# A change to a kernel

A Trainium2 kernel in raw Bass. Each change is traced through the code before it is run; then its result is given, and at the end why.

## The inputs

From the reference program:

~~~python
D_MODEL = 1024
BATCH = 1
SEQ = 256
DEPTH = 2
N_MIXERS = 2
HEAD_DIM = 64
N_HEADS = D_MODEL // HEAD_DIM
ATTN_WIDTH = N_HEADS * HEAD_DIM
ROPE_THETA = 10000.0
NORM_EPS = 1e-6
NSA_KV_HEADS = 2
NSA_GROUP = N_HEADS // NSA_KV_HEADS
NSA_KV_WIDTH = NSA_KV_HEADS * HEAD_DIM
NSA_BRANCHES = 3
CMP_LEN = 32
CMP_STRIDE = 16
CMP_HIDDEN = 256
SLC_LEN = 64
SLC_TOP = 16
WIN_LEN = 512
NSA_IN = ATTN_WIDTH + 6 * NSA_KV_WIDTH + ATTN_WIDTH + NSA_BRANCHES * N_HEADS
SLC_Q_BLOCK = 32
WIN_Q_BLOCK = 128
DIL_PATTERNS = ((128, 1), (512, 4), (2048, 16))
DIL_GROUP_HEADS = (N_HEADS - 2 * (N_HEADS // 3), N_HEADS // 3, N_HEADS // 3)
DIL_IN = 4 * ATTN_WIDTH
DIL_Q_BLOCK = 32
DEPTH_2 = 1
CONV_A_WIDTH = 512
CONV_A_K = 3
DN_HEADS = 8
DN_DK = 128
DN_DV = 128
DN_CONV_K = 5
CHUNK = 64
DN_QK = DN_HEADS * DN_DK
DN_VW = DN_HEADS * DN_DV
N_BRANCH = 2
D_FF = 2816
N_MOD = 9
EPS = 1e-6
IN_COLS = sum(SPLIT_SIZES)
SPLIT_OFFSETS = tuple(int(v) for v in np.cumsum(SPLIT_SIZES)[:-1])
def setup_inputs(seed=0):
    out = dict(first_inputs(seed))
    for name, value in second_inputs(seed + 1).items():
        if name != "x":
            out[name + "_2"] = value
    return out
def setup_inputs(seed=0):
    import zlib
    import numpy as np
    out = dict(_drawn_inputs(seed))
    spreads = {}
    factors = {'norm_g': 3.882,
     'ada_b': 3.415,
     'nsa_pe_k': 8.0,
     'nsa_pe_v': 7.076,
     'nsa_ck_w1': 3.04,
     'nsa_ck_w2': 2.987,
     'norm_ffn1_2': 5.51,
     'norm_mix_2': 2.919,
     'a_log_fwd_2': 2.958,
     'dn_norm_2': 63.535,
     'norm_ffn2_2': 21.918,
     'norm_final_2': 8.697}
    for name, (base, spread) in spreads.items():
        noise = np.random.default_rng([zlib.crc32(name.encode()), seed]).standard_normal(out[name].shape)
        drawn = base * np.exp(spread * noise) if base else spread * noise
        out[name] = jnp.asarray(drawn.astype(out[name].dtype))
    for name, factor in factors.items():
        out[name] = (out[name] * factor).astype(out[name].dtype)
    return out
~~~

## The kernel

This version passes the check below. Parts that the changes do not touch are left out, as marked.

~~~python
from contextlib import ExitStack
import numpy as np
import concourse.bass as bass
from concourse import mybir
P = 128
T = 256
TT = T // P
D = 1024
KC = D // P
NH, DH = 16, 64
G, HG = 2, 8
SCALE = DH ** -0.5
# ... lines 13 to 17 left out
DN_HEADS, DN_D = 8, 128
# ... lines 19 to 25 left out
ACT = mybir.ActivationFunctionType
AX = mybir.AxisListType.X
CHUNKS = 2
UNIT = 512 * CHUNKS
RING = 6
# ... lines 31 to 36 stand in the diff
BESIDE = (("nsa", 4), ("nsa", 5), ("dil", 6), ("dil", 7))
HP = 4
BEHIND = 20
DIL_MASK = ((0, 6, "window"), (6, 11, 4), (11, 16, 16))
N_LEVELS = 6
HALF = P // 2
def constants():
    p = np.arange(P)
    parts, where, at = [], {}, 0
    def add(name, a):
        nonlocal at
        a = np.asarray(a, np.float32).reshape(P, -1)
        parts.append(a)
# ... lines 50 to 87 left out
ADA_ON_PE = (3,)
class Plan:
    def __init__(self, stages):
        self.units = []
        self.count = {"split": 0, "pe": 0, "ada": 0}
        self.outputs = {}
        self.freers = []
        self.pair, self.prev, last = [], [], {}
# ... lines 96 to 98 left out
        for kind, key, lots, freers in stages:
            first = len(self.units)
            consumer = {"ada": "ada", "pe": "pe", "gemm": "split", "ada_mix": None, "beside": None}[kind]
            for i, dmas in enumerate(lots):
                if kind == "ada_mix":
                    consumer = "pe" if key[i] in ADA_ON_PE else "ada"
                elif kind == "beside":
                    consumer = "ada" if key[i][0] == "ada" else "split"
                slot = len(self.units) % RING
                self.slot_total[slot] += 16 * len(dmas)
                self.arrive.append(self.slot_total[slot])
                self.units.append((dmas, consumer, self.count[consumer]))
                self.count[consumer] += 1
            units = list(range(first, len(self.units)))
            if kind == "ada":
                for u in units:
                    self.ada_at[u] = key[1]
            if kind == "ada_mix":
                for n in range(4):
                    self.outputs["ada", n] = (None, [u for u, m in zip(units, key) if m == n])
                self.ada_at.update((u, n) for u, n in zip(units, key) if n not in ADA_ON_PE)
            elif kind == "beside":
                for name in dict.fromkeys(key):
                    mine = [u for u, m in zip(units, key) if m == name]
                    self.outputs[name] = (None if name[0] == "ada" else len(self.freers), mine)
                    if name[0] == "ada":
                        self.ada_at.update((u, name[1]) for u in mine)
                    else:
                        self.add_output(name, freers, last)
            elif kind == "gemm":
                self.outputs[key] = (len(self.freers), units)
                self.add_output(key, freers, last)
# ... lines 131 to 146 left out
    def add_output(self, key, freers, last):
        pair = 3 if key in BESIDE else (1 + sum(p < 2 for p in self.pair)) % 2
        self.freers.append(freers)
        self.pair.append(pair)
        self.prev.append(last.get(pair))
        last[pair] = len(self.freers) - 1
    def free_count(self, eng, tt, o):
        return sum(eng in f[tt] for f in self.freers[:o + 1])
def column_units(w, width_cols, kc_total, kc=CHUNKS):
    lots = []
    for k0 in range(0, kc_total, kc):
        kn = min(kc, kc_total - k0)
        dmas, at = [], 0
        for ap, c0, cn in w:
            dmas.append((ap[k0 * P:(k0 + kn) * P, c0:c0 + cn].rearrange("(k p) n -> p k n", p=P), kn, width_cols, at, cn))
            at += cn
        lots.append(dmas)
# ... lines 164 to 168 left out
Z_AT = 3 * CONV_A + QKV
BA_AT = Z_AT + DN_HEADS * DN_D
GATE_W = 416
def first_stages(A):
# ... lines 173 to 175 left out
    ada0, ada1 = A["ada_w"][0], A["ada_w"][1]
    w, o, ck, cv = A["nsa_w_in"][0], A["nsa_w_out"][0], A["nsa_ck_w1"][0], A["nsa_cv_w1"][0]
    dw, do = A["dil_w_in"][0], A["dil_w_out"][0]
    a2 = A["w_ada_2"][0]
    def ada(n):
        src = (ada0, ada1, a2)[min(n // 6, 2)]
        c = 512 * (n - 6 * min(n // 6, 2))
        return ("ada", ("ada", n), column_units([(src, c, 512)], 512, KC), None)
    def gemm(stage, j, ap, c, n, freers, kc=KC):
        return ("gemm", (stage, j), column_units([(ap, c, n)], n, kc), freers)
    order = (0, 0, 3, 0, 0, 1, 3, 1, 1, 1, 3, 2, 2, 3, 2, 2)
    lots = {n: iter(ada(n)[2]) for n in range(4)}
    s = [("ada_mix", order, [next(lots[n]) for n in order], None)]
    kw_gates = ("gemm", ("nsa", 3), column_units([(w, 1536, 256), (w, 2816, 48)], 304, KC), both)
    def beside(outputs, adas, lead):
        big = [(key, dmas) for key, ap, c in outputs for dmas in column_units([(ap, c, 512)], 512, KC)]
        small = [(("ada", n), dmas) for n in adas for dmas in ada(n)[2]]
        order = []
        for i, unit in enumerate(big):
            order += [unit] + small[lead * i:lead * (i + 1)]
        return ("beside", [key for key, _ in order], [dmas for _, dmas in order], act)
    s += [gemm("nsa", 2, w, 1024, 512, both), ada(4), kw_gates, ada(5)]
    s += [gemm("nsa", 0, w, 0, 512, both), ada(6), gemm("nsa", 1, w, 512, 512, both), ada(7)]
    s += [("pe", ("cmp", 0), column_units([(ck, 0, 256)], 256, 16, 2 * CHUNKS), None),
          ("pe", ("cmp", 1), column_units([(cv, 0, 256)], 256, 16, 2 * CHUNKS), None)]
    s.append(beside([(("nsa", 4 + j), w, 1792 + 512 * j) for j in range(2)], range(8, 12), 2))
# ... lines 202 to 210 stand in the diff
    dve, act = {0: ("dve",), 1: ("dve",)}, {0: ("act",), 1: ("act",)}
    gated = {0: ("gated",), 1: ("gated",)}
    s = []
    def ffn(name, up, down, adas):
        for j in range(FFN_OUTS):
            s.append(("gemm", (name + "_up", j),
                      column_units([(up, 256 * j, 256), (up, D_FF + 256 * j, 256)], 512, KC), dve))
            if j in adas:
# ... lines 219 to 225 stand in the diff
    both = {0: ("dve", "act"), 1: ("dve", "act")}
    s.append(gemm("ba", 0, w, BA_AT, GATE_W, both))
    for j in range(3):
        s.append(gemm("ca", j, w, CONV_A * j, CONV_A, (act, act, dve)[j]))
# ... lines 230 to 243 stand in the diff
    t += turns("qkv", 12, "act") + turns("prod", 2) + turns("cab", 2, "dve") + turns("v", 4) + turns("grow", 1, "act")
    t += turns("y_b", 4, "dve") + turns("merged", 4, "dve")
    return t + turns("norm4", 4, "dve") + turns("ffn2_h", FFN_OUTS, "dve")
def turns(name, n, reader=None):
    return [(name, b, reader or ("act", "dve")[b % 2]) for b in range(n)]
def left_order(last_block):
    names = [("norm0", 4), ("nsa_o", 4), ("norm1", 4), ("dil_o", 4)]
    if last_block == 2:
        names += [("norm2", 4), ("ffn1_h", FFN_OUTS), ("norm3", 4), ("y_a", 2), ("y_b", 4), ("merged", 4),
# ... lines 253 to 265 left out
def build(nc, A, const_ap, out, last_block=2):
    ctx = ExitStack()
    with ctx:
# ... lines 269 to 285 left out
        ada_acc = sb("ada_acc", [P, SUMS, 512])
        mod_shift = sb("mod_shift", [P, 5, KC])
        mod_tmp = sb("mod_tmp", [P, 4])
# ... lines 289 to 304 left out
        bank = [ctx.enter_context(nc.psum_tensor(f"bank{i}", [P, 512], F32))[:, :] for i in range(8)]
# ... lines 306 to 340 left out
        ada_summed = sem("ada_summed")
        mod_ready = sem("mod_ready")
        dve_chain = sem("dve_chain")
# ... lines 344 to 357 left out
        stages, ada_stage, gemm_stage = first_stages(A)
        if last_block == 2:
            stages += second_stages(A, ada_stage, gemm_stage)
        plan = Plan(stages)
# ... lines 362 to 368 left out
        def turn_count(name, b):
            i = TURN_AT[name, b]
            return sum(e == TURNS[i][2] for n, _, e in TURNS[:i + 1] if n == "norm0" or (n, 0) not in LEFT_AT)
# ... lines 372 to 377 left out
        def stream_to(who, last):
            eng = ENG[who]
            if stream_end[who] is not None:
                last = min(last, stream_end[who])
            while streamed[who] <= last:
                u = streamed[who]
                streamed[who] += 1
                dmas, consumer, v = plan.units[u]
                if consumer == "split":
                    n = dmas[0][1] * dmas[0][2]
                    raw, hi, lo = ring[:, u % RING, 0:n], w_hi[:, v % SPLIT, 0:n], w_lo[:, v % SPLIT, 0:n]
                    if who == "act":
                        await_unit(eng, u)
                        if v >= SPLIT:
                            eng.wait_ge(hi_used, v - SPLIT + 1)
                            e, ordinal = plan.rest_of[plan.split_units[v - SPLIT]]
                            eng.wait_ge(lo_ready[e], ordinal + 1)
                        eng.copy(hi, raw).then_inc(hi_ready, 1)
                    elif who == plan.rest_of[u][0]:
                        eng.wait_ge(hi_ready, v + 1)
                        if v >= SPLIT:
                            eng.wait_ge(parts_used, v - SPLIT + 1)
                        eng.tensor_tensor(lo, raw, hi.bitcast(F32), ALU.subtract).then_inc(lo_ready[who], 1)
                elif consumer == "ada" and who == "dve":
# ... lines 402 to 408 stand in the diff
            v = plan.units[plan.outputs[stage, j][1][-1]][2] + int(more * (KC // 2 // CHUNKS))
            stream_to(who, plan.split_units[min(v, len(plan.split_units) - 1)])
        lefts_used = set()
        def gemm(pe, stage, j, left, ready, n, kc_total=KC):
            for _ in gemm_steps(pe, stage, j, left, ready, n, kc_total):
                pass
# ... lines 415 to 509 left out
        def await_turns_read(eng, name, banks):
# ... lines 511 to 513 left out
            for e in ("dve", "act"):
                last = [b for b in banks if turn_reader(name, b) == e]
                if last:
                    eng.wait_ge(turn_read[e], turn_count(name, last[-1]))
        def ada_step(n, kk):
            dve, link = nc.vector, chain["dve"]
            u = plan.outputs["ada", n][1][kk // CHUNKS]
            acc = ada_acc[:, n % SUMS, :]
            if n >= SUMS and kk == 0 and n - SUMS not in ADA_ON_PE:
                dve.wait_ge(ada_summed, n - SUMS + 1 - sum(a < n - SUMS for a in ADA_ON_PE))
# ... lines 524 to 541 left out
        def ada_beside(n0, i):
            n, kk = n0 + i // 8, i % 8
            ada_step(n, kk)
            if kk % CHUNKS == CHUNKS - 1:
                u = plan.outputs["ada", n][1][kk // CHUNKS]
# ... lines 547 to 559 stand in the diff
                                   start=True, stop=True)
            else:
                for c in range(4):
                    r = 4 * n + c
                    mm = pe.matmul(bank[6][:, c * P:(c + 1) * P], ones, acc[:, c * P:(c + 1) * P],
                                   start=True, stop=False)
                    mm = pe.matmul(bank[6][:, c * P:(c + 1) * P], bias_pick(r), rows[0:120, 2, :],
                                   start=False, stop=True)
            mm.then_inc(ada_summed, 1)
        def ada_direct(pe, n, first, last):
            acc = bank[n][:, 0:16]
            for i, u in enumerate(plan.outputs["ada", n][1]):
                if not first <= i < last:
# ... lines 573 to 584 left out
        def ada_collect_up_to(n):
            while collected[0] < n:
                ada_collect(collected[0])
        def ada_collect(n):
            dve, link = nc.vector, chain["dve"]
# ... lines 590 to 609 stand in the diff
            else:
                row = gate_row[:, layer % 2, 512 * (part % 2):512 * (part % 2) + 512]
                half_ffn = 0.5 if layer in (2, 4) else 1.0
                dve.tensor_scalar(row, bank[6][:, :], half_ffn, None, ALU.mult).then_inc(mod_ready, 1)
        def norm0_pool(pool):
# ... lines 615 to 635 left out
        def norm0_left_dve(dve):
            dve.wait_ge(mod_ready, 4)
# ... lines 638 to 654 left out
        RESIDUALS = ("nsa_out", "dil_out", "ffn1_down", "mix_out", "ffn2_down")
        A_HALF, B_HALF = slice(0, 512), slice(512, D)
        def stat_at(layer, field, tt, gained=False):
            return stat[:, 6 if gained else layer + 1, field, tt:tt + 1]
        def residual_half_dve(dve, layer):
            stage = RESIDUALS[layer]
            for tt in range(TT):
# ... lines 662 to 664 left out
                dve.wait_ge(mod_ready, 6 * layer + 5)
# ... lines 666 to 680 left out
        def residual_tile_dve(dve, layer, tt):
# ... lines 682 to 684 left out
            dve.wait_ge(mod_ready, 6 * layer + 6)
# ... lines 686 to 696 left out
        def square(act, layer, tt, half, gained=False):
# ... lines 698 to 746 left out
        def norm_turn(pe, layer, tt, h):
            name, b = f"norm{layer + 1}", 2 * tt + h
# ... lines 749 to 757 left out
        def shift_left_act(act, layer, tt, h):
            name, b = f"norm{layer + 1}", 2 * tt + h
            act.wait_ge(mod_ready, 6 * layer + 10)
# ... lines 761 to 768 left out
        def split_left_dve(dve, layer, tt, h):
            name, b = f"norm{layer + 1}", 2 * tt + h
# ... lines 771 to 776 left out
        def norm_dve(dve, layer, link):
            last, first = plan.outputs[RESIDUALS[layer], 1][1], plan.outputs[NORMED[layer]][1]
            stream_to("dve", last[-1])
# ... lines 780 to 785 left out
            stream_to("dve", first[1])
            split_left_dve(dve, layer, 1, 0)
            stream_to("dve", first[2])
            split_left_dve(dve, layer, 1, 1)
            stream_to("dve", first[3])
        def norm_act(act, layer):
            last, first = plan.outputs[RESIDUALS[layer], 1][1], plan.outputs[NORMED[layer]][1]
            stream_to("act", last[3])
            square_half_act(act, layer)
            stream_to("act", last[-1])
            square_tile_act(act, layer, 0)
            stream_to("act", first[0])
            shift_left_act(act, layer, 0, 0)
            stream_to("act", first[1])
            shift_left_act(act, layer, 0, 1)
            square_tile_act(act, layer, 1)
            stream_to("act", first[3])
# ... lines 803 to 809 left out
        def into_norm(pe, layer, left, ready, kc_total=KC):
            last = gemm_steps(pe, RESIDUALS[layer], 1, left, ready, 512, kc_total, by_tile=4)
            first = gemm_steps(pe, *NORMED[layer], from_lhs, f"norm{layer + 1}", 512, by_tile=4, hi_first=True)
            tile = 3 * KC
            for _ in range(6 * (kc_total - KC) + tile + TURN_BEHIND[0]):
                next(last)
            norm_turn(pe, layer, 0, 0)
            for _ in last:
# ... lines 818 to 876 left out
        class Attention:
# ... lines 878 to 940 left out
            def dve(self, dve, link, weigh, beside, last_masked, first_half):
                n = len(self.items)
                for p in range(self.steps + 2):
                    if p < self.steps:
                        for i in (2 * p, 2 * p + 1):
                            self.mask(dve, i)
                        dve.wait_ge(self.masked_done, 2 * p + 2)
                        dve.tensor_scalar(self.bias[:, 2 * p:2 * p + 2, :], self.top[:, 2 * p:2 * p + 2, :], -SCALE, None,
                                          ALU.mult).then_inc(self.bias_ready, 1)
                        beside(2 * p)
                        if p == self.steps - 1:
                            last_masked()
                    if 0 <= 2 * p - 1 < n:
                        self.copy_turned(dve, 2 * p - 1)
                    if p == self.steps:
                        first_half()
                    if p < self.steps:
                        beside(2 * p + 1)
                    if p >= 3 and p % 2 == 1:
                        weigh((p - 3) // 2)
# ... lines 961 to 974 left out
            def act(self, act, beside):
                for p in range(self.steps + 1):
# ... lines 977 to 981 left out
                    if p < self.steps:
                        self.exps(act, 2 * p + 1)
                        beside(p)
# ... lines 985 to 1020 left out
        ROPES = [("nsa", 2), ("nsa", 3), ("nsa", 0), ("nsa", 1), ("dil", 0), ("dil", 1), ("dil", 2), ("dil", 3)]
# ... lines 1022 to 1052 left out
        def nsa_dve(dve, link):
# ... lines 1054 to 1086 left out
            stream_end["dve"] = plan.outputs["ada", 7][1][-1]
            rope_parts(dve, ("nsa", 1), lambda tt: gemm_bank("nsa", 1, tt)[:, :], 8)
            stream_end["dve"] = None
            ada_collect_up_to(8)
# ... lines 1091 to 1143 left out
            def weigh(grp):
# ... lines 1145 to 1160 left out
            def first_half():
                dve.wait_ge(o_added, 4)
                gated(0)
            nsa_att.dve(dve, link, weigh, lambda i: ada_beside(8, i), lambda: None, first_half)
            last = nsa_att.groups - 1
            o = nsa_o[:, :, NH - HP:NH, :]
            dve.wait_ge(nsa_att.pv_read, last + 1)
            link(dve.tensor_tensor(o, o, o_part[:, last % 2, :, :, :], ALU.add))
            turned_left_dve(dve, "nsa_o", range(2))
            stream_to("dve", out_units[0])
            dve.wait_ge(o_added, last)
            gated(1)
            stream_to("dve", out_units[2])
            turned_left_dve(dve, "nsa_o", range(2, 4))
            stream_ahead("dve", "nsa_out", 0)
            ada_collect_up_to(12)
        def await_rotation(act, j, tt):
            act.wait_ge(bank_free["dve", tt], plan.free_count("dve", tt, plan.outputs["nsa", j][0]))
        def nsa_act(act):
# ... lines 1180 to 1197 left out
            for j in range(2):
                stream_end["act"] = plan.outputs["ada", 7][1][-1]
# ... lines 1200 to 1210 left out
            stream_to("act", plan.outputs["nsa", 4][1][1])
# ... lines 1212 to 1223 left out
        BESIDE_UNITS = {stage: [u for s, j in BESIDE if s == stage for u in plan.outputs[s, j][1]] for stage in ("nsa", "dil")}
        def beside_act(act, stage, unit, take, z):
            units = BESIDE_UNITS[stage]
            if take:
                take_beside(act, stage, {"nsa": 4, "dil": 6}[stage], z)
            stream_to("act", units[min(unit, len(units) - 1)])
# ... lines 1230 to 1234 left out
        def await_z(dve, stage, half):
# ... lines 1236 to 1238 left out
            for tt in range(TT):
                last = [key for key in BESIDE if key[0] == stage][-1]
                dve.wait_ge(bank_free["act", tt], plan.free_count("act", tt, plan.outputs[last][0]))
# ... lines 1242 to 1251 left out
        def rounded_halves_act(act, name, units, stage, z):
            stream_to("act", units[1])
            turned_left_act(act, name, range(2))
            silu_z_rest(act, stage, z)
            stream_to("act", units[2])
            turned_left_act(act, name, range(2, 4))
            stream_to("act", units[3])
        def nsa_pool(pool):
# ... lines 1260 to 1262 left out
            stream_end["pool"] = plan.outputs["ada", 7][1][-1]
# ... lines 1264 to 1266 left out
            for grp in range(nsa_att.groups - 1):
                stream_to("pool", units[min(grp + 2, len(units) - 1)])
# ... lines 1269 to 1276 left out
            stream_to("pool", units[-1])
# ... lines 1278 to 1293 left out
        def nsa_pe(pe):
            def project(j, n=512):
                gemm(pe, "nsa", j, from_lhs, "norm0", n)
            project(2)
            ada_sum(pe, 4)
            project(3, 304)
            ada_sum(pe, 5)
# ... lines 1301 to 1311 left out
            ada_sum(pe, 6)
            project(1)
            ada_sum(pe, 7)
            for kv in range(2):
                pe.wait_ge(blocks_ready, kv + 1)
                if kv == 0:
                    pe.wait_ge(mod_ready, 8)
# ... lines 1319 to 1349 left out
            pe.wait_ge(mod_ready, 8)
# ... lines 1351 to 1377 left out
            for n in range(8, 12):
                ada_sum(pe, n)
            into_norm(pe, 0, from_lhs, "nsa_o")
        dil = Space(nsa_rope_end)
        dil_q, dil_k, dil_v = [dil.take(TT, NH, DH) for _ in range(3)]
        dil_z = dil.take(TT, D)
        dil_qT, dil_kT = dil.take(KC, T), dil.take(KC, T)
        dil_o = dil.take(TT, NH, DH)
        lse, lse_e = dil.take(TT, NH), dil.take(TT, NH)
        lse_top, lse_sum, alpha_den = [dil.take(TT) for _ in range(3)]
        alpha = dil.take(TT, 3)
# ... lines 1389 to 1391 left out
        def dil_item(h):
            return (lambda tt: dil_qT[head_rows(h), h // 2, tt * P:(tt + 1) * P],
                    lambda: dil_kT[head_rows(h), h // 2, :], dil_mask(h), lambda kt: dil_v[:, kt, h, :])
        dil_att = Attention("dil_att", Space(0), dil.take(4, 3 * P), [dil_item(h) for h in range(NH)])
        lse_shifted, lse_exp = sem("lse_shifted"), sem("lse_exp")
# ... lines 1397 to 1409 stand in the diff
                weight = dil_att.rden[:, grp, :, :].rearrange("p t (h o) -> p t h o", o=1)
                dve.tensor_tensor(dil_o[:, :, HP * grp:HP * (grp + 1), :], dil_att.results(grp),
                                  weight.broadcast_to([P, TT, HP, DH]), ALU.mult).then_inc(dil_att.pv_read, 1)
            def shift_tops():
                tops = dil_att.top.rearrange("p h t -> p t h")
# ... lines 1415 to 1417 left out
            def group_weights():
                dve.wait_ge(dil_att.exp_done, NH)
                dve.wait_ge(lse_exp, 1)
                link(dve.tensor_tensor(lse_e, lse_e, dil_att.den.rearrange("p h t -> p t h"), ALU.mult))
# ... lines 1422 to 1432 left out
            def gated(half):
                await_z(dve, "dil", half)
# ... lines 1435 to 1440 left out
                                                           ALU.mult, ALU.mult)
                ins.then_inc(o_ready, 1)
            out_units = plan.outputs["dil_out", 0][1]
            def first_half():
# ... lines 1445 to 1451 stand in the diff
            gated(1)
# ... lines 1453 to 1458 stand in the diff
                    await_output(act, "dil", j, tt)
                    act.copy(dil_v[:, tt, 8 * (j - 4):8 * (j - 4) + 8, :], gemm_bank("dil", j, tt).rearrange(
                        "p (h d) -> p h d", d=DH)).then_inc(bank_free["act", tt], 1)
                if j == 4:
# ... lines 1463 to 1465 left out
            dil_att.act(act, lambda p: beside_act(act, "dil", p + 2, p == 4, dil_z))
            act.wait_ge(lse_shifted, 1)
            act.activation(lse_e, lse, ACT.Exp, scale=SCALE).then_inc(lse_exp, 1)
            silu_z(act, "dil", dil_z)
            rounded_halves_act(act, "dil_o", plan.outputs["dil_out", 0][1], "dil", dil_z)
        def dil_pool(pool):
            for j, d in enumerate((dil_q, dil_q, dil_k, dil_k)):
                rope_add(pool, ("dil", j), lambda tt: [d[:, tt, 8 * (j % 2):8 * (j % 2) + 8, :]], 8)
            stream_ahead("pool", "dil", 7, 0)
            residual_half_pool(pool, 1)
            rstd_pool(pool, 1)
        def dil_pe(pe):
# ... lines 1478 to 1484 stand in the diff
                if j == 5:
# ... lines 1486 to 1498 stand in the diff
        first_gain, last_gain = dil_z[:, 0, :], gate_row[:, 1, :]
        GAINS = {1: (first_gain, 1, gained), 4: (last_gain, 2, result)}
        silu_done, h_ready = sem("silu_done"), sem("h_ready")
        ffn = Space(0)
        up_a, up_h = ffn.take(2, TT, 256), ffn.take(2, TT, 256)
        assert ffn.at <= UP_AT and UP_AT + 2 * FC * T <= ARENA
# ... lines 1505 to 1515 stand in the diff
                            await_turn(dve, name + "_h", j - 2)
# ... lines 1517 to 1528 stand in the diff
                if j < FFN_OUTS:
                    for tt in range(TT):
                        await_output(act, name + "_up", j, tt)
                        act.activation(up_a[:, j % 2, tt, :], gemm_bank(name + "_up", j, tt)[:, 0:256],
# ... lines 1533 to 1544 stand in the diff
                        pe.wait_ge(bank_free["dve", tt], plan.free_count("dve", tt, o))
                    turn(pe, name + "_h", j - 1, [(up_h[:, (j - 1) % 2, tt, h * P:(h + 1) * P], P, P, h * T + tt * P)
                                                  for h in range(2) for tt in range(TT)])
            gemm(pe, name + "_down", 0, from_up, name + "_h", 512, kc_total=FC)
        def from_up(k, tt):
# ... lines 1550 to 1600 left out
        g_ready, g_summed, g_cum_ready = sem("g_ready"), sem("g_summed"), sem("g_cum_ready")
# ... lines 1602 to 1632 left out
        def stream_part(who, i, unit):
            stream_to(who, plan.outputs[PROJECTIONS[i]][1][unit])
        def mix_dve(dve, link):
# ... lines 1636 to 1678 left out
            dve.tensor_copy(g_off, bank[6][:, 32:48]).then_inc(g_cum_ready, 1)
# ... lines 1680 to 1717 left out
            for b in range(4):
# ... lines 1719 to 1724 left out
                    src = turn_bank("v", b).rearrange("p (h d) -> p h d", h=4)
                ins = dve.tensor_tensor(v_hat[:, tt, hh:hh + 4, :], src,
                                        k_len[:, tt, hh:hh + 4].rearrange("p (h o) -> p h o", o=1).broadcast_to([P, 4, DN_D]),
                                        ALU.mult)
                if turn_reader("v", b) == "dve":
# ... lines 1730 to 1737 stand in the diff
                    s = sig[:, tt, 0, 512 * j:512 * (j + 1)]
                    dve.tensor_tensor(s, s, gemm_bank("a_out", j, tt)[:, :], ALU.mult).then_inc(bank_free["dve", tt], 1)
            delta_dve(dve, link)
            b_units, m_units = plan.outputs["b_out", 0][1], plan.outputs["mix_out", 0][1]
            stream_to("dve", b_units[2])
            turned_left_dve(dve, "y_b", (2, 3))
            dve.wait_ge(d["y"], 2 * DN_HEADS)
            for j in range(2):
# ... lines 1746 to 1754 left out
                stream_to("dve", m_units[2 * j + 1])
# ... lines 1756 to 1760 left out
        def mix_act(act):
# ... lines 1762 to 1782 left out
            for tt in range(TT):
                act.wait_ge(bank_free["dve", tt], plan.free_count("dve", tt, o))
                act.activation(beta[:, tt, :], gemm_bank("ba", 0, tt)[:, 0:16], ACT.Sigmoid)
                act.activation(sig[:, tt, 0, 0:GATE_W - 32], gemm_bank("ba", 0, tt)[:, 32:GATE_W],
# ... lines 1787 to 1820 left out
            for j in range(4):
                at = GATE_W * (j + 1) - 32
                for tt in range(TT):
                    await_output(act, "gate", j, tt)
                    act.activation(sig_all[:, tt, at:at + GATE_W], gemm_bank("gate", j, tt)[:, 0:GATE_W],
# ... lines 1826 to 1829 left out
            stream_to("act", b_units[2])
# ... lines 1831 to 1834 left out
            stream_to("act", m_units[1])
            turned_left_act(act, "merged", (2, 3))
            stream_to("act", m_units[3])
# ... lines 1838 to 1865 left out
        def mix_pe(pe):
# ... lines 1867 to 1873 left out
            for i in range(1, 7):
                steps = gemm_steps(pe, *PROJECTIONS[i], from_lhs, "norm3", GATE_W if i == 6 else 512)
# ... lines 1876 to 1880 left out
            for j in range(3):
                gemm(pe, "ca", j, from_lhs, "norm3", 512)
            pe.wait_ge(g_ready, 1)
            pe.wait_ge(mod_ready, 24)
# ... lines 1885 to 1905 left out
            for tt in range(TT):
                mm = pe.transpose(bank[7][:, T + tt * 16:T + tt * 16 + 16], qk_rows[0:16, tt * P:(tt + 1) * P],
                                  ident[0:16, 0:16])
            mm.then_inc(qk_turned, 1)
            for b in range(2):
# ... lines 1911 to 1928 stand in the diff
            delta_pe(pe)
            pe.wait_ge(d["y"], DN_HEADS)
            pe.wait_ge(d["u_far"], 2 * ROUNDS)
            turn_tokens(pe, "y_b", lambda tt, c: y_b[:, tt, c, :], [0])
            pe.wait_ge(d["o_scaled"], 2 * ROUNDS)
# ... lines 1934 to 2005 left out
            return mm
        def delta_pe(pe):
            for tt in range(TT):
                for e in ("dve", "act"):
# ... lines 2010 to 2016 stand in the diff
                    if r and a == 0:
                        pe.wait_ge(d["o_scaled"], at_lane(r - 1, n))
                    for dr in range(2):
                        c = dr * DN_HEADS + head(r, n, a)
# ... lines 2021 to 2121 left out
        def delta_dve(dve, link):
# ... lines 2123 to 2125 left out
            for r in range(ROUNDS):
# ... lines 2127 to 2201 left out
                for n, L in enumerate(lanes):
                    h = head(r, n)
                    if (r, n) == (ROUNDS - 1, 1):
                        stream_end["dve"] = None
                        stream_to("dve", plan.outputs["b_out", 0][1][0])
# ... lines 2207 to 2218 left out
        def delta_act(act):
            b_units = plan.outputs["b_out", 0][1]
            stream_end["act"] = None
            for r in range(ROUNDS):
# ... lines 2223 to 2255 left out
                for n, L in enumerate(lanes):
# ... lines 2257 to 2263 left out
                    if r == ROUNDS - 1:
                        if n == 0:
                            stream_to("act", b_units[0])
                        else:
                            turned_left_act(act, "y_b", (0, 1))
                            stream_to("act", b_units[1])
        def delta_pool(pool):
            for r in range(ROUNDS):
# ... lines 2272 to 2281 left out
                                           ALU.mult).then_inc(d["level"], 1)
                for n in range(2):
                    h = head(r, n)
                    pool.wait_ge(d["mean"], at_lane(r, n))
                    pool.tensor_tensor(y_r[:, h:h + 2, :], y_ms[:, h:h + 2, :],
# ... lines 2287 to 2293 stand in the diff
            ffn_dve(dve, "ffn2", 4)
            final_dve(dve, link)
        def second_act(act):
            ffn_act(act, "ffn1")
            norm_act(act, 2)
            for i, name in enumerate(("a_log_fwd_2", "a_log_bwd_2", "dt_bias_fwd_2", "dt_bias_bwd_2")):
                act.dma_start(head_row[:, 8 * i:8 * i + 8], A[name][0].partition_broadcast(P)).then_inc(rows_in, 16)
            act.dma_start(dn_gain, A["dn_norm_2"][0].partition_broadcast(P)).then_inc(rows_in, 16)
# ... lines 2302 to 2304 left out
            act.dma_start(last_gain, A["norm_final_2"].partition_broadcast(P)).then_inc(gain_in, 16)
            ffn_act(act, "ffn2")
            final_act(act)
        def second_pool(pool):
            stream_ahead("pool", "ffn1_up", FFN_OUTS - 1, 0)
            residual_half_pool(pool, 2)
            rstd_pool(pool, 2)
            stream_ahead("pool", "ca", 2, 0)
            mix_pool(pool)
# ... lines 2314 to 2320 stand in the diff
            for _ in gemm_steps(pe, "ffn2_down", 1, from_up, "ffn2_h", 512, FC, by_tile=4):
                pass
        def final_dve(dve, link):
            gain, _, result = GAINS[4]
            stream_to("dve", plan.outputs["ffn2_down", 1][1][-1])
# ... lines 2326 to 2331 left out
        def final_act(act):
            _, _, result = GAINS[4]
            last = plan.outputs["ffn2_down", 1][1]
            stream_to("act", last[3])
            square_half_act(act, 4)
            stream_to("act", last[-1])
# ... lines 2338 to 2345 left out
        def _(sp):
            for u, (dmas, consumer, _) in enumerate(plan.units):
                if u >= RING:
# ... lines 2349 to 2352 left out
                    else:
                        sp.wait_ge({"pe": pe_units, "ada": ada_units}[who], ordinal + 1)
# ... lines 2355 to 2363 left out
        def _(act):
            at = 0
            for ap, n in param_rows(A):
                act.dma_start(rows[at:at + n, 0, :], ap).then_inc(params_in, 16)
                at += n
            act.dma_start(rows[0:120, 1, :], A["conv_dn_2"][0].rearrange("k (r c) -> (k r) c", c=P)).then_inc(params_in, 16)
            act.dma_start(rows[0:24, 2, :], A["ada_b"][0].rearrange("(r c) -> r c", c=P)).then_inc(params_in, 16)
            act.dma_start(rows[24:48, 2, :], A["ada_b"][1].rearrange("(r c) -> r c", c=P)).then_inc(params_in, 16)
            act.dma_start(rows[48:120, 2, :], A["b_ada_2"][0].rearrange("(r c) -> r c", c=P)).then_inc(params_in, 16)
            act.dma_start(const[:, 0:FIRST_CONST], const_ap[:, 0:FIRST_CONST]).then_inc(params_in, 16)
            act.dma_start(x[:, :, :], A["x"][0].rearrange("(t p) d -> p t d", p=P)).then_inc(x_in, 16)
# ... lines 2375 to 2378 left out
            for twice in range(2):
                act.dma_start(w2k[:, :, twice, :], A["nsa_ck_w2"][0].rearrange("(c p) d -> p c d", p=P)).then_inc(w2_in, 16)
            act.dma_start(w2v, A["nsa_cv_w2"][0].rearrange("(c p) d -> p c d", p=P)).then_inc(w2_in, 16)
# ... lines 2382 to 2386 left out
            act.dma_start(first_gain, A["final_g"].partition_broadcast(P)).then_inc(gain_in, 16)
# ... lines 2388 to 2390 left out
        def _(pool):
            pool.wait_ge(params_in, 16 * (len(param_rows(A)) + 5))
# ... lines 2393 to 2397 left out
        def _(dve):
# ... lines 2399 to 2405 left out
            stream_to("dve", plan.outputs["ada", 0][1][1])
            norm0_dve(dve, link)
            stream_to("dve", plan.outputs["ada", 2][1][-1])
            ada_collect_up_to(4)
# ... lines 2410 to 2418 left out
        def _(pe):
            pe.wait_ge(params_in, 16 * (len(param_rows(A)) + 5))
# ... lines 2421 to 2427 left out
            ada_sum(pe, 0)
            ada_direct(pe, 3, 1, 3)
            ada_sum(pe, 1)
            ada_direct(pe, 3, 3, 4)
            ada_sum(pe, 2)
# ... lines 2433 to 2436 left out
def param_rows(A):
    def r(ap):
        return ap.rearrange("(r c) -> r c", c=P)
    return [(r(A["c"][0]), 8), (r(A["c_2"][0]), 8), (r(A["norm_g"][0]), 8), (r(A["norm_g"][1]), 8),
            (r(A["norm_ffn1_2"][0]), 8), (r(A["norm_mix_2"][0]), 8), (r(A["norm_ffn2_2"][0]), 8),
            (A["nsa_pe_k"][0].rearrange("(r a) d -> r (a d)", a=2), 16),
            (A["nsa_pe_v"][0].rearrange("(r a) d -> r (a d)", a=2), 16),
            (A["conv_a_2"][0].rearrange("k (r c) -> (k r) c", c=P), 12)]
# ... lines 2445 to 2450 left out
_INS = ["x", "c", "norm_g", "ada_w", "ada_b", "nsa_w_in", "nsa_pe_k", "nsa_pe_v", "nsa_ck_w1", "nsa_ck_w2",
        "nsa_cv_w1", "nsa_cv_w2", "nsa_w_out", "dil_w_in", "dil_w_out", "final_g", "c_2", "w_ada_2", "b_ada_2",
        "norm_ffn1_2", "w_ffn1_up_2", "w_ffn1_down_2", "norm_mix_2", "w_in_2", "conv_a_2", "conv_dn_2",
        "a_log_fwd_2", "dt_bias_fwd_2", "a_log_bwd_2", "dt_bias_bwd_2", "dn_norm_2", "w_a_out_2", "w_b_out_2",
        "w_out_2", "norm_ffn2_2", "w_ffn2_up_2", "w_ffn2_down_2", "norm_final_2"]
# ... lines 2456 to 2472 left out
~~~

## The check

Each version is built for the chip and then run in the instruction-level simulator with its race detector on. The run must end, and the outputs must be finite and agree with the reference within bounds. A version can fail by a data race, a semaphore race, a deadlock, NaN or inf, wrong values, a read of memory that it has not written, or a refusal by the build. The simulator fills memory that was never written with NaN and refuses most reads of bytes that still belong to an earlier tile.

## Change 1, to the kernel above

~~~diff
--- before.py
+++ after.py
@@ -31,6 +31,9 @@
 SPLIT = 4
 POOL_STAGES = ()
 SUMS = 4
+FFN_ADAS = {"ffn1": {j: 15 + j for j in range(1, 9)}, "ffn2": {1: 28, 2: 29}}
+TOGETHER = range(12, 16)
+COLLECTED_BEFORE = {13: 12, 25: 24, 26: 25, 27: 26, **{n: n - 1 for n in range(17, 24)}, 29: 28}
 TURN_IN_UNIT = 12
 TURN_BEHIND = (16, 10, 4)
 NORMED = (("dil", 0), ("ffn1_up", 0), ("qkv", 0), ("ffn2_up", 0))
@@ -202,9 +205,9 @@
     s += [gemm("nsa_out", j, o, 512 * j, 512, gated) for j in range(2)]
     for j in range(6):
         s.append(gemm("dil", j, dw, 512 * j, 512, dve if j < 4 else act))
-        if j:
-            s.append(ada(11 + j))
-    s.append(beside([(("dil", 6 + j), dw, 512 * (6 + j)) for j in range(2)], range(17, 19), 1))
+        if j >= 4:
+            s.append(ada(8 + j))
+    s.append(beside([(("dil", 6 + j), dw, 512 * (6 + j)) for j in range(2)], range(14, 16), 1))
     s += [gemm("dil_out", j, do, 512 * j, 512, gated) for j in range(2)]
     return s, ada, gemm
 def second_stages(A, ada, gemm):
@@ -219,7 +222,7 @@
                 s.append(ada(adas[j]))
         for j in range(2):
             s.append(gemm(name + "_down", j, down, 512 * j, 512, gated, FC))
-    ffn("ffn1", A["w_ffn1_up_2"][0], A["w_ffn1_down_2"][0], {j: 17 + j for j in range(2, 7)})
+    ffn("ffn1", A["w_ffn1_up_2"][0], A["w_ffn1_down_2"][0], FFN_ADAS["ffn1"])
     w = A["w_in_2"][0]
     for j in range(6):
         s.append(gemm("qkv", j, w, 3 * CONV_A + 512 * j, 512, act))
@@ -230,14 +233,16 @@
     for j in range(2):
         s += [gemm("z", j, w, Z_AT + 512 * j, 512, act), ada(24 + j)]
     for j in range(4):
-        s += [gemm("gate", j, w, BA_AT + GATE_W * (j + 1), GATE_W, act), ada(26 + j)]
+        s += [gemm("gate", j, w, BA_AT + GATE_W * (j + 1), GATE_W, act)]
+        if j < 2:
+            s.append(ada(26 + j))
     for j in range(2):
         s.append(gemm("a_out", j, A["w_a_out_2"][0], 512 * j, 512, dve, CONV_A // P))
     for j in range(2):
         s.append(gemm("b_out", j, A["w_b_out_2"][0], 512 * j, 512, dve))
     for j in range(2):
         s.append(gemm("mix_out", j, A["w_out_2"][0], 512 * j, 512, gated))
-    ffn("ffn2", A["w_ffn2_up_2"][0], A["w_ffn2_down_2"][0], {})
+    ffn("ffn2", A["w_ffn2_up_2"][0], A["w_ffn2_down_2"][0], FFN_ADAS["ffn2"])
     return s
 def second_turns():
     t = turns("norm2", 4, "dve") + turns("ffn1_h", FFN_OUTS, "dve") + turns("norm3", 4, "dve")
@@ -402,7 +407,7 @@
                     n = plan.ada_at[u]
                     part = plan.outputs["ada", n][1].index(u)
                     if part == 0 and n >= SUMS:
-                        ada_collect_up_to(n)
+                        ada_collect_up_to(COLLECTED_BEFORE.get(n, n))
                     for kk in range(CHUNKS * part, CHUNKS * (part + 1)):
                         ada_step(n, kk)
         def stream_ahead(who, stage, j, more=1):
@@ -547,13 +552,17 @@
                 assert all(plan.units[v][1] != "ada" and plan.rest_of.get(v, "-")[0] != "dve"
                            for v in range(streamed["dve"], u))
                 streamed["dve"] = u + 1
+        def sum_columns(n):
+            if n in TOGETHER:
+                return bank[7][:, 4 * (n % 6):4 * (n % 6) + 4]
+            return bank[n] if n < SUMS else bank[7]
         def ada_sum(pe, n):
             _, units = plan.outputs["ada", n]
             pe.wait_ge(ada_units, plan.units[units[-1]][2] + 1)
             if n >= SUMS:
-                pe.wait_ge(mod_ready, n)
+                pe.wait_ge(mod_ready, min(TOGETHER) if n in TOGETHER else n)
             acc = ada_acc[:, n % SUMS, :]
-            sums = bank[n] if n < SUMS else bank[7]
+            sums = sum_columns(n)
             if n % 6 < 4:
                 for c in range(4):
                     mm = pe.matmul(sums[:, c:c + 1], acc[:, c * P:(c + 1) * P], ones[:, 0:1],
@@ -590,20 +599,23 @@
             assert collected[0] == n, n
             collected[0] += 1
             layer, part = n // 6, n % 6
-            sums = (bank[n] if n < SUMS else bank[7])[:, 0:4]
+            sums = sum_columns(n)[:, 0:4]
             if n in ADA_ON_PE:
                 dve.wait_ge(pe_units, plan.units[plan.outputs["ada", n][1][-1]][2] + 1)
                 dve.wait_ge(mod_ready, n)
                 link(dve.tensor_reduce(mod_tmp[:, :], bank[n][:, 0:16].rearrange("p (i c) -> p c i", c=4), AX, ALU.add))
                 sums = mod_tmp[:, :]
             else:
-                dve.wait_ge(ada_summed, n + 1 - sum(a < n for a in ADA_ON_PE))
+                last = max(TOGETHER) if n in TOGETHER else n
+                dve.wait_ge(ada_summed, last + 1 - sum(a < last for a in ADA_ON_PE))
             half = slice(4 * (part % 2), 4 * (part % 2) + 4)
             bias = cols[:, 2, 4 * n:4 * n + 4]
             if part < 2:
                 dve.tensor_tensor(mod_shift[:, layer, half], sums, bias, ALU.add).then_inc(mod_ready, 1)
             elif part < 4:
                 gain = cols[:, 0, 16 + 8 * layer + half.start:16 + 8 * layer + half.stop]
+                if n in TOGETHER:
+                    dve.wait_ge(mod_ready, n)
                 link(dve.tensor_tensor(mod_tmp[:, :], sums, bias, ALU.add))
                 dve.scalar_tensor_tensor(mod_scale[:, layer, half], mod_tmp[:, :], 1.0, gain,
                                          ALU.add, ALU.mult).then_inc(mod_ready, 1)
@@ -1397,13 +1409,10 @@
         def dil_dve(dve, link):
             for j in range(4):
                 rope_parts(dve, ("dil", j), lambda tt: gemm_bank("dil", j, tt)[:, :], 8)
-                if j:
-                    ada_collect_up_to(11 + j)
             stream_ahead("dve", "dil", 4)
             read_turns("dve", "dil_q", lambda b: dil_qT[:, 2 * b:2 * b + 2, :].rearrange("p c t -> p (c t)"), range(4))
-            stream_to("dve", plan.outputs["ada", 16][1][-1])
+            stream_to("dve", plan.outputs["ada", 13][1][-1])
             read_turns("dve", "dil_k", lambda b: dil_kT[:, 2 * b:2 * b + 2, :].rearrange("p c t -> p (c t)"), range(4))
-            ada_collect_up_to(17)
             def weigh(grp):
                 dil_att.reciprocal(dve, grp, link)
                 dve.wait_ge(dil_att.pv_done, HP * (grp + 1))
@@ -1445,7 +1454,7 @@
                 group_weights()
                 dve.wait_ge(dil_att.pv_read, 2)
                 gated(0)
-            dil_att.dve(dve, link, weigh, lambda i: ada_beside(17, i), shift_tops, first_half)
+            dil_att.dve(dve, link, weigh, lambda i: ada_beside(14, i), shift_tops, first_half)
             dve.wait_ge(dil_att.pv_read, dil_att.groups)
             turned_left_dve(dve, "dil_o", range(2))
             stream_to("dve", out_units[0])
@@ -1453,6 +1462,7 @@
             stream_to("dve", out_units[2])
             turned_left_dve(dve, "dil_o", range(2, 4))
             stream_ahead("dve", "dil_out", 0, 0)
+            ada_collect_up_to(16)
         def dil_act(act):
             for j in (4, 5):
                 for tt in range(TT):
@@ -1478,7 +1488,6 @@
             for j in range(6):
                 if j:
                     gemm(pe, "dil", j, from_lhs, "norm1", 512)
-                    ada_sum(pe, 11 + j)
                 if j == 4:
                     pe.wait_ge(rope_done, 12)
                     turn_tokens(pe, "dil_q", lambda tt, c: dil_q[:, tt, 2 * c:2 * c + 2, :].rearrange("p h d -> p (h d)"), range(4))
@@ -1486,13 +1495,15 @@
                     pe.wait_ge(rope_done, 16)
                     turn_tokens(pe, "dil_k", lambda tt, c: dil_k[:, tt, 2 * c:2 * c + 2, :].rearrange("p h d -> p (h d)"), range(4))
             await_turns_read(pe, "dil_k", range(4))
-            pe.wait_ge(mod_ready, 17)
+            pe.wait_ge(mod_ready, 12)
             await_banks(pe, "dil", 4)
             await_banks(pe, "dil", 5)
             products = beside_products(pe, "dil", (6, 7), "norm1", 12)
             dil_att.pe(pe, products, 108 - BEHIND)
             by_halves(pe, "dil_out", "dil_o", 2, lambda tt, c: dil_o[:, tt, 2 * c:2 * c + 2, :].rearrange("p h d -> p (h d)"),
                       products)
+            for n in range(12, 16):
+                ada_sum(pe, n)
             into_norm(pe, 1, from_lhs, "dil_o")
         gained = dil_q.rearrange("p t h d -> p t (h d)")
         result = Space(UP_AT + 2 * FC * T).take(TT, D)
@@ -1505,11 +1516,13 @@
         def up_pair(b):
             return [u[:, 2 * b:2 * b + 2, :].rearrange("p c t -> p (c t)") for u in (up_hi, up_lo)]
         FFN_AT = {"ffn1": 0, "ffn2": 1}
-        def ffn_dve(dve, name, layer, adas=()):
+        def ffn_dve(dve, name, layer):
             base = 2 * FFN_OUTS * FFN_AT[name]
             for j in range(FFN_OUTS + 1):
                 if j < FFN_OUTS:
                     stream_ahead("dve", name + "_up", j)
+                    if j - 2 in FFN_ADAS[name]:
+                        ada_collect_up_to(FFN_ADAS[name][j - 2] + 1)
                     for tt in range(TT):
                         dve.wait_ge(silu_done, base + 2 * j + tt + 1)
                         if j >= 2:
@@ -1517,12 +1530,8 @@
                         dve.tensor_tensor(up_h[:, j % 2, tt, :], up_a[:, j % 2, tt, :],
                                           gemm_bank(name + "_up", j, tt)[:, 256:512],
                                           ALU.mult).then_inc(bank_free["dve", tt], 1)
-                if 0 <= j - 1 < len(adas):
-                    ada_collect_up_to(adas[j - 1] + 1)
                 if j >= 1:
                     turned_left_dve(dve, name + "_h", [j - 1], up_pair)
-            if adas:
-                ada_collect_up_to(adas[-1] + 1)
             residual_half_dve(dve, layer)
         def ffn_act(act, name):
             for j in range(FFN_OUTS + 1):
@@ -1533,12 +1542,12 @@
                                        ACT.Silu).then_inc(silu_done, 1)
                 if j >= 1:
                     turned_left_act(act, name + "_h", [j - 1], up_pair)
-        def ffn_pe(pe, name, norm, adas=()):
+        def ffn_pe(pe, name, norm):
             for j in range(FFN_OUTS + 1):
                 if 0 < j < FFN_OUTS:
                     gemm(pe, name + "_up", j, from_lhs, norm, 512)
-                if j < len(adas):
-                    ada_sum(pe, adas[j])
+                if j - 1 in FFN_ADAS[name]:
+                    ada_sum(pe, FFN_ADAS[name][j - 1])
                 if j >= 1:
                     o = plan.outputs[name + "_up", j - 1][0]
                     for tt in range(TT):
@@ -1730,8 +1739,10 @@
                     ins.then_inc(turn_read["dve"], 1)
                 else:
                     link.mark(ins)
+            stream_to("dve", plan.outputs["gate", 3][1][-1])
+            ada_collect_up_to(27)
             stream_ahead("dve", "a_out", 0, 0)
-            ada_collect_up_to(30)
+            ada_collect_up_to(28)
             for j in range(2):
                 for tt in range(TT):
                     await_output(dve, "a_out", j, tt)
@@ -1911,18 +1922,18 @@
                 turn(pe, "cab", b, [(ca_b[:, tt, (2 * b + h) * P:(2 * b + h + 1) * P], P, P, h * T + tt * P)
                                     for h in range(2) for tt in range(TT)])
             gemm(pe, "z", 0, from_lhs, "norm3", 512)
-            pe.wait_ge(g_cum_ready, 1)
-            ada_sum(pe, 24)
             pe.wait_ge(qkv_ready, 12)
             for b in range(4):
                 tt, hh = b // 2, 4 * (b % 2)
                 turn(pe, "v", b, [(vT[:, hh + h, tt * P:(tt + 1) * P], P, P, h * P) for h in range(4)])
             turn(pe, "grow", 0, [(g_cum[:, tt, :], P, 16, tt * P) for tt in range(TT)])
             gemm(pe, "z", 1, from_lhs, "norm3", 512)
-            ada_sum(pe, 25)
+            pe.wait_ge(g_cum_ready, 1)
+            ada_sum(pe, 24)
             for j in range(4):
                 gemm(pe, "gate", j, from_lhs, "norm3", GATE_W)
-                ada_sum(pe, 26 + j)
+                if j < 3:
+                    ada_sum(pe, 25 + j)
             for j in range(2):
                 gemm(pe, "a_out", j, lambda k, tt: [y[:, k, tt * P:(tt + 1) * P] for y in (y_a_hi, y_a_lo)], "y_a", 512,
                      kc_total=CONV_A // P)
@@ -2010,7 +2021,7 @@
                     pe.wait_ge(bank_free[e, tt], plan.free_count(e, tt, plan.outputs["a_out", 1][0]))
             await_turns_read(pe, "grow", [0])
             await_turns_read(pe, "v", range(4))
-            pe.wait_ge(mod_ready, 30)
+            pe.wait_ge(mod_ready, 28)
             for r in range(ROUNDS):
                 for n, a in ORDER:
                     L = lanes[n]
@@ -2287,7 +2298,7 @@
                                        C("minus_half").rearrange("p (o i) -> p o i", o=1).broadcast_to([P, 2, TT]),
                                        ALU.pow).then_inc(d["rms"], 1)
         def second_dve(dve, link):
-            ffn_dve(dve, "ffn1", 2, range(17, 24))
+            ffn_dve(dve, "ffn1", 2)
             norm_dve(dve, 2, link)
             mix_dve(dve, link)
             norm_dve(dve, 3, link)
@@ -2314,7 +2325,7 @@
             residual_half_pool(pool, 4)
             rstd_pool(pool, 4)
         def second_pe(pe):
-            ffn_pe(pe, "ffn1", "norm2", range(17, 24))
+            ffn_pe(pe, "ffn1", "norm2")
             into_norm(pe, 2, from_up, "ffn1_h", FC)
             mix_pe(pe)
             ffn_pe(pe, "ffn2", "norm4")
~~~

### Trace

1. Hunks, in order.
- Constants: `FFN_ADAS` (16 to 23 after `ffn1_up` 1 to 8; 28 and 29 after `ffn2_up` 1 and 2), `TOGETHER` 12 to 15, `COLLECTED_BEFORE`.
- `first_stages`: ada 12 and 13 follow dil 4 and 5; 14 and 15 go beside dil 6 and 7.
- `second_stages`: ffn lists; 26 and 27 follow gate 0 and 1; 28 and 29 leave the mixer.
- `stream_to`: the collect bound becomes a lookup.
- `sum_columns`, `ada_sum`, `ada_collect`: bank 7 columns for 12 to 15, waits on `mod_ready` and `ada_summed`.
- `dil_dve`, `dil_pe`: collects and sums removed; four sums after `by_halves`, collect to 16 at the end; the PE wait falls from 17 to 12.
- `ffn_dve`, `ffn_pe`: ada 16 to 23, 28 and 29 by table.
- `mix_dve`, `mix_pe`, `delta_pe`: stream to gate 3, collect 27 then 28; the `g_cum_ready` wait and `ada_sum` 24 move behind `z` 1; the last wait is 28.
- `second_dve`, `second_pe`: arguments dropped.

2. Coverage. dil gives 12, 13, 14, 15; ffn1 gives `15 + j`, j = 1..8, so 16..23; the mixer gives 24..27; ffn2 gives 28, 29. With `FFN_OUTS` = 2816/256 = 11, j = 8 exists and `j - 2` reaches 8 at j = 10. All 30 remain in order, which `assert collected[0] == n` needs.

3. Accumulator slots, `n % 4`. Ada 12..15 take slots 0..3. `ada_step` waits on the sum of `n - SUMS`: 12 needs ada 8, 15 needs ada 11; all four come from the nsa PE code before `into_norm(pe, 0, ...)`. Ada 13 looks up 12 in `COLLECTED_BEFORE`, already collected; 14 and 15 enter through `ada_beside(14, i)`, i = 0..15, which calls `ada_step` without a collect. No wait here needs a sum that comes later.

4. Bank 7 columns: 12, 13, 14, 15 have n % 6 = 0..3, so columns 0:4, 4:8, 8:12, 12:16, disjoint. Could DVE read the bank while PE writes the next sum? `last = max(TOGETHER)`, so every collect waits for `ada_summed` 16 - 1 = 15, the sum of 15. As the Trainium skill's PSUM page states, two engines on one bank and quadrant collide even at different columns; this wait covers the bank. Each sum is one start/stop matmul per column here, so cleared written bits do not hurt finished columns. Ada 16 writes bank 6 after `mod_ready` 16.

5. `mod_tmp`. Collects 14 and 15 both write it, without a PE round trip between. `dve.wait_ge(mod_ready, n)` at 15 waits for 14's `scalar_tensor_tensor`, which increments to 15. The reuse is closed by that added wait.

6. Bank 7 against dil 6 and 7. `BESIDE` outputs have pair 3. `wait_ge(mod_ready, 12)` before the products suffices for earlier sums: the last collected was 11. Afterwards the four sums follow `by_halves` on `dil_o`; `gated(1)` begins with `await_z`, which there waits for ACT's `bank_free` of the last beside output. The wait on `o_ready` inside `by_halves` is left out, but the nsa sums 8..11 sit after the same chain.

7. Norm 2. `shift_left_act` waits for 6*1 + 10 = 16. `ada_collect_up_to(16)` ends `dil_dve`, after dil_out 0 is streamed, and PE issues the sums before `into_norm`. No circle.

8. ffn1 by hand. DVE j = 1 streams ada 16, slot 0, needing the sum of 12. j = 2 streams ada 17 with bound 16. PE j = 2 sums 16 after its gemm. DVE j = 3 reaches ada 18 with bound 17 and collects 16; PE j = 3 sums 17 after `mod_ready` 17. Middle: DVE j = 6 streams ada 21, bound 20, collecting 19, summed at PE j = 5. Last: DVE j = 8 streams 23 and collects 21; j = 9 collects 22; PE j = 9 sums 23 after `mod_ready` 23; DVE j = 10 collects 23. `SPLIT` = 4: streaming two units of the next output needs only parts of the current gemm, which precedes the sum on PE. Residual 2 waits for 17 and 18, satisfied. Gate row 0 is rewritten by 16 and 17 after residual 0, row 1 by 22 and 23 after residual 1.

9. Mixer streaming. Ada 26 now needs 24 collected, whose sum follows `z` 1; the old bound needed the sum of 25, also after `z` 1. Ada 27 needs the sum of 25, after gate 0, as the old bound needed 26's there. Could gate 3 stall? PE waits for `mod_ready` 27 before gate 3; DVE reaches gate 3's last unit using parts freed by gate 2, then `ada_collect_up_to(27)` supplies it before a_out needs gate 3's parts. The order of the two added lines is what prevents a cycle.

10. `g_cum_ready`. `turn(pe, "grow", 0, [(g_cum[:, tt, :]...` formerly had this wait ahead of it; now the wait stands after the turn and after `z` 1. Is g_cum's write still ordered with the PE read? The turn itself prints no data wait. Before it PE waits, among others, on `g_ready`, `qkv_ready` 12, whatever lines 1885 to 1905 hold ahead of the `qk_rows` transposes, and inside the `cab` turns, the `z` 0 gemm and the `v` turns. DVE copies g_off at line 1679, ahead of its v work; who increments `qkv_ready` and who writes `qk_rows` is left out. If either comes from DVE after line 1679, the read is ordered; otherwise it is a race unless another wait orders it. The printed lines do not decide it.

11. Bank 7 and `ada_sum` 24: the wait moved with it, so the sum's protection is unchanged and the sum itself is later.

12. ffn2. Ada 28 (slot 0) needs the sum of 24, 29 that of 25; PE sums them at j = 2 and 3; DVE collects at j = 3 and 4. `delta_pe` waits 28, supplied. Residual 4 waits 29 and 30, satisfied before `residual_half_dve`. Gate row 0 is free since residual 2; `last_gain` lies in row 1. The bias operands `rows` and `bias_pick` are read later than before; no printed line rewrites them.

13. Weighing: slots, banks, counts and cycles close on printed lines, and the added DVE lines fit those cycles. The riskiest access is the grow turn's read of `g_cum`; the orders weighed here are `qkv_ready` 12 and the qk chain, neither shown in full. With no printed line proving it unordered, a pass is forecast, with a data race there as the main alternative.

Verdict before the run: it passes the check (chance of passing: 62 in 100).

### Result

The version passed the check. It also gave the right result on a Trainium2 chip.

## Why change 1 passed

A near version failed with a data race:

~~~text
RaceCondition: Single-core race (core 0)
WRITE(mod_tmp) without proper synchronization with prior op READ(mod_tmp) which is DVE instruction #633, but this WRITE is only synchronized with DVE instructions through #632.
Prior Instruction I-4635 : DVE TensorScalarPtr wait:S[dve_chain]>=103 out=[dt.float32@mod_scale_set+16:[[40, 128], [1, 4]]] in=[dt.float32@mod_tmp_set:[[4, 128], [1, 4]], 1, dt.float32@cols_set+32:[[384, 128], [1, 4]]] op0=AluOpType.add reverse0=False op1=AluOpType.mult reverse1=False apply_transpose=False is_tensor_scalar_addr=False is_scalar_tensor_tensor=True is_tensor_tensor_scan=False negate_second_output=False  update:S[mod_ready]++1
[cut]
~~~

From that version to this one:

~~~diff
--- before.py
+++ after.py
@@ -615,4 +615,6 @@
             elif part < 4:
                 gain = cols[:, 0, 16 + 8 * layer + half.start:16 + 8 * layer + half.stop]
+                if n in TOGETHER:
+                    dve.wait_ge(mod_ready, n)
                 link(dve.tensor_tensor(mod_tmp[:, :], sums, bias, ALU.add))
                 dve.scalar_tensor_tensor(mod_scale[:, layer, half], mod_tmp[:, :], 1.0, gain,
@@ -1738,4 +1740,6 @@
                 else:
                     link.mark(ins)
+            stream_to("dve", plan.outputs["gate", 3][1][-1])
+            ada_collect_up_to(27)
             stream_ahead("dve", "a_out", 0, 0)
             ada_collect_up_to(28)
~~~

The weakest place is the back-to-back pair of collects 14 and 15. Each writes `mod_tmp` with `tensor_tensor`, then reads it in `scalar_tensor_tensor`.

For the other scale parts from `SUMS` on, a PE round trip orders the reuse (collect 3 has its own `dve.wait_ge(mod_ready, n)`): `ada_sum(n)` waits for `mod_ready` n, and DVE then waits for that sum. Under `TOGETHER`, `max(TOGETHER)` gives a wait for `ada_summed` 15 in every collect. It is already met at 15 and says nothing about collect 14's read.

The added `dve.wait_ge(mod_ready, n)` does: that read's instruction makes `mod_ready` 15, so at n = 15 the overwrite follows it.

The near version lacked this line. It also lacked the two lines in `mix_dve`, which run after the access that the message names and cannot order it. Its message names a WRITE(mod_tmp) ordered only through #632 while the READ is #633. The reader has output `mod_scale_set+16` and gain `cols_set+32`, which fit layer 2, first half, so n = 14; the next printed write of `mod_tmp` after that read is collect 15's `tensor_tensor`.

The deciding rule comes from the message: queue order on DVE did not count as ordering this read and the later write. The VectorE page measures only the read-after-write case without a semaphore. This version also passed on the chip; no chip run of the near version is shown.

The trace in hindsight. Step 5 decided it: collect 15 waits for `mod_ready` 15, which collect 14's reader supplies. Step 13 ranks the grow turn's read of `g_cum` as riskiest, but the near version's run shows the `mod_tmp` reuse was the live hazard. Step 10 stayed open on left-out lines about `qkv_ready` and `qk_rows`. The simulator pass settles that its race detector found that read ordered, not which line orders it. Step 6 also rested partly on a left-out wait inside `by_halves`.

To carry over. When several results are summed together and collected back to back, check whether the per-item cross-engine wait that was removed also protected a shared scratch tile, and find the wait that follows its last read before the next write.
